# A change to a kernel

A Trainium2 kernel in raw Bass. Each change is traced through the code before it is run; then its result is given, and at the end why.

## The inputs

From the reference program:

~~~python
D_MODEL = 1024
BATCH = 1
SEQ = 1024
DEPTH = 1
NORM_EPS = 1e-6
RWKV_HEAD = 64
RWKV_HEADS = 8
RWKV_DIM = RWKV_HEADS * RWKV_HEAD
DECAY_LORA = 64
ICLR_LORA = 64
GATE_LORA = 160
GN_EPS = 64e-5
MLA_HEADS = 8
Q_LORA = 256
KV_LORA = 128
NOPE_DIM = 64
ROPE_DIM = 32
V_DIM = 64
ROPE_THETA = 10000.0
Q_BLOCK = 128
D_FF = 4 * D_MODEL
RWKV_SIZES = (RWKV_DIM, RWKV_DIM, RWKV_DIM, DECAY_LORA, ICLR_LORA, GATE_LORA)
RWKV_COLS = 3 * RWKV_DIM + DECAY_LORA + ICLR_LORA + GATE_LORA
IN_SIZES = (RWKV_COLS, Q_LORA, KV_LORA, ROPE_DIM, D_MODEL, D_MODEL)
IN_COLS = RWKV_COLS + Q_LORA + KV_LORA + ROPE_DIM + 2 * D_MODEL
kernel_name = 'hybrid_rwkv7_mla_gated_block'
_drawn_inputs = setup_inputs
def setup_inputs(seed: int = 0) -> dict:
    key = jax.random.key(seed)
    ks = jax.random.split(key, 32)
    f32 = jnp.float32
    L = DEPTH
    def nrm(k, shape, scale):
        return jax.random.normal(k, shape, f32) * scale
    def gain(k, shape):
        return 1.0 + 0.05 * jax.random.normal(k, shape, f32)
    return {
        'x': jax.random.normal(ks[0], (BATCH, SEQ, D_MODEL), f32),
        'positions': jnp.broadcast_to(jnp.arange(SEQ, dtype=jnp.int32)[None, :], (BATCH, SEQ)),
        'norm_mix': gain(ks[1], (L, D_MODEL)),
        'w_in': nrm(ks[2], (L, D_MODEL, IN_COLS), D_MODEL ** -0.5),
        'mu_shift': jax.random.uniform(ks[3], (L, RWKV_COLS), f32, 0.0, 1.0),
        'w0': jax.random.uniform(ks[4], (L, RWKV_DIM), f32, -6.0, 1.0),
        'w_up': nrm(ks[5], (L, DECAY_LORA, RWKV_DIM), 0.5 * DECAY_LORA ** -0.5),
        'a0': nrm(ks[6], (L, RWKV_DIM), 0.5),
        'a_up': nrm(ks[7], (L, ICLR_LORA, RWKV_DIM), 0.5 * ICLR_LORA ** -0.5),
        'g_up': nrm(ks[8], (L, GATE_LORA, RWKV_DIM), GATE_LORA ** -0.5),
        'k_k': 0.85 + 0.05 * jax.random.normal(ks[9], (L, RWKV_DIM), f32),
        'k_a': gain(ks[10], (L, RWKV_DIM)),
        'r_k': nrm(ks[11], (L, RWKV_HEADS, RWKV_HEAD), 0.1),
        'ln_w': gain(ks[12], (L, RWKV_DIM)),
        'ln_b': nrm(ks[13], (L, RWKV_DIM), 0.02),
        'w_o_rwkv': nrm(ks[14], (L, RWKV_DIM, D_MODEL), RWKV_DIM ** -0.5),
        'q_norm': gain(ks[15], (L, Q_LORA)),
        'w_uq': nrm(ks[16], (L, Q_LORA, MLA_HEADS * (NOPE_DIM + ROPE_DIM)), Q_LORA ** -0.5),
        'kv_norm': gain(ks[17], (L, KV_LORA)),
        'w_ukv': nrm(ks[18], (L, KV_LORA, MLA_HEADS * (NOPE_DIM + V_DIM)), KV_LORA ** -0.5),
        'w_o_mla': nrm(ks[19], (L, MLA_HEADS * V_DIM, D_MODEL), (MLA_HEADS * V_DIM) ** -0.5),
        'w_out': nrm(ks[20], (L, D_MODEL, D_MODEL), D_MODEL ** -0.5),
        'norm_ffn': gain(ks[21], (L, D_MODEL)),
        'w_ff_up': nrm(ks[22], (L, D_MODEL, D_FF), D_MODEL ** -0.5),
        'w_ff_down': nrm(ks[23], (L, D_FF, D_MODEL), D_FF ** -0.5),
        'norm_final': gain(ks[24], (D_MODEL,)),
    }
def setup_inputs(seed=0):
    import zlib
    import numpy as np
    out = dict(_drawn_inputs(seed))
    spreads = {}
    factors = {'w_up': 7.22,
     'k_k': 29.616,
     'k_a': 3.076,
     'ln_w': 17.054,
     'ln_b': 40.959,
     'q_norm': 8.0,
     'kv_norm': 8.0,
     'norm_ffn': 3.563,
     'r_k': 3.512}
    for name, (base, spread) in spreads.items():
        noise = np.random.default_rng([zlib.crc32(name.encode()), seed]).standard_normal(out[name].shape)
        drawn = base * np.exp(spread * noise) if base else spread * noise
        out[name] = jnp.asarray(drawn.astype(out[name].dtype))
    for name, factor in factors.items():
        out[name] = (out[name] * factor).astype(out[name].dtype)
    return out
~~~

## The kernel

This version passes the check below. Parts that the changes do not touch are left out, as marked.

~~~python
import numpy as np
import concourse.bass as bass
from concourse import mybir
from contextlib import ExitStack
F32, F32R, I32 = mybir.dt.float32, mybir.dt.float32r, mybir.dt.int32
ALU = mybir.AluOpType
ACT = mybir.ActivationFunctionType
AXX = mybir.AxisListType.X
P = 128
T, D, FF = 1024, 1024, 4096
NT, KD, NF = T // P, D // P, FF // P
HALF = 512
NH = 8
RH = 64
RD = NH * RH
RC = RD // P
LORA_G = 160
RWKV_COLS = 3 * RD + 64 + 64 + LORA_G
NRC = -(-RWKV_COLS // P)
# ... lines 20 to 23 left out
CH = 64
NC = T // CH
BL = 32
# ... lines 27 to 42 left out
WINDOWS = [("z", 12), ("z", 0), ("z", 4), ("z", 8), ("z", 13), ("z", 1), ("z", 5), ("z", 9), ("g", 2),
# ... lines 44 to 50 left out
def shifted(w):
    return sum(kind == "z" for kind, _ in WINDOWS[:w + 1])
def stored_gates(w):
    return sum(kind == "g" for kind, _ in WINDOWS[w % 2:w + 1:2])
TAIL = WINDOWS.index(("z", NRC - 1))
# ... lines 56 to 62 stand in the diff
        [(kind, g, j) for j in range(2) for kind in ("x", "rot")] + [(kind, g, j) for kind in ("q", "k") for j in range(NH // 2)]]
OUTS += [("v", i // 4, i) for i in range(NT)]
BANKS = (2, 6, 7, 4, 5, 3, 0, 1)
def evacuated_act(n):
    return sum(kind in "qk" or kind == "v" and j % 2 == 0 for kind, _, j in OUTS[:n + 1])
# ... lines 68 to 83 left out
        self.sem, self.base, self.n = sem, 0, 0
# ... lines 85 to 96 left out
        self.sem, self.start = sem, start
# ... lines 98 to 136 left out
def program(nc, a, out):
    ctx = ExitStack()
    top = {}
    def place(at_kb, *tensors):
        with ExitStack() as here:
            if at_kb:
                here.enter_context(nc.sbuf_tensor(f"gap{len(top)}", [P, int(at_kb * KB)], F32))
            got = [here.enter_context(nc.sbuf_tensor(n, s, t)) for n, s, t in tensors]
        used = at_kb + sum(int(np.prod(s[1:])) for _, s, _ in tensors) / KB
        top[tensors[0][0]] = used
        assert used <= 207, (tensors[0][0], used)
        return got
    def sem(name):
        return ctx.enter_context(nc.semaphore(name))
    with ctx:
# ... lines 152 to 181 left out
        oT, = place(187, ("oT", [P, 4, T], F32))
        fw_raw, fw_hi = place(179, ("fw_raw", [P, KD, P], F32), ("fw_hi", [P, KD, P], F32R))
        fz, fw_lo = place(179, ("fz", [P, T], F32)) + place(203, ("fw_lo", [P, KD, P], F32R))
        rT = vrow
# ... lines 186 to 191 stand in the diff
            ("ar", [P, RC, 2, T], F32), ("zk", [P, RC, T], F32), ("bT", [P, RC, T], F32))
        wau = cmask[:].rearrange("p a b -> p (a b)")
        lcs = rope_t[:].rearrange("p a h j -> p (a h j)")
        lst, = place(203.3125, ("lst", [P, NT * 2 * BL], F32))
# ... lines 196 to 204 stand in the diff
        vT, = place(91, ("vT", [P, NT, RC, P], F32))
        assert top["mq_even"] <= 91 and top["tt"] <= 139.3125 and top["zdif"] == 203.3125
        mq = (mq_even, mq_odd)
        cm3 = cmask[:, 0, 0:3 * CH]
        yin = place(11, ("yin_hi", [P, RC, T], F32R), ("yin_lo", [P, RC, T], F32R))
        oin = place(171.3125, ("oin_hi", [P, RC, T], F32R), ("oin_lo", [P, RC, T], F32R))
        gT, oraw = place(144, ("gT", [P, RC, T], F32)) + place(123.25, ("oraw", [P, RC, T], F32))
        wo_raw, wo_hi, wo_lo = place(107, ("wo_raw", [P, 2, 2, RC, P], F32), ("wo_hi", [P, 2, 2, RC, P], F32R),
# ... lines 213 to 221 stand in the diff
        wout_raw0, wout_raw2 = place(107, ("wout_raw0", [P, 6, D], F32)) + place(163, ("wout_raw2", [P, 2, D], F32))
# ... lines 223 to 266 left out
        h_dram = nc.dram_tensor("h_spill", [NT, P, D], F32)
        f_dram = nc.dram_tensor("f_spill", [7, NG, P, HALF], F32)
        l_dram = nc.dram_tensor("l_spill", [RC, NT * 2, P, BL], F32)
        l21_dram = nc.dram_tensor("l21_spill", [RC, 2, BL, NT * 2 * BL], F32)
        x_dram = nc.dram_tensor("x_spill", [NT * NH, 2, 2, BL, BL], F32)
# ... lines 272 to 277 stand in the diff
        ps = [ctx.enter_context(nc.psum_tensor(f"bank{i}", [P, 512], F32)) for i in range(8)]
# ... lines 279 to 290 left out
        s_wch = sem("wc_and_early_gate_hi_done")
        s_wcl = sem("wc_and_early_gate_lo_done")
# ... lines 293 to 302 left out
        s_cth = sem("cT_hi_done")
        s_ctl = sem("cT_lo_done")
# ... lines 305 to 334 left out
        s_spo = sem("o_spilled")
# ... lines 336 to 341 stand in the diff
        s_sg = sem("decay_and_iclr_sigmoids")
# ... lines 343 to 363 left out
        s_ln = sem("ln_loaded")
        s_msk = sem("chunk_masks")
        s_tn = sem("naturals_transposed")
        s_nat = sem("naturals_evacuated")
        s_pr = [sem(f"products_head{h}") for h in range(2)]
        s_m = [sem(f"products_masked_head{h}") for h in range(2)]
        s_ibm = sem("inverse_block_products")
# ... lines 371 to 374 left out
        s_twm = sem("solved_mv_product")
        s_tw = sem("solved_mv_evacuated")
        s_tam = sem("solved_a_product")
# ... lines 378 to 389 left out
        s_yn = sem("y_normed")
        s_bv = sem("bonus_made")
        s_pn = sem("y_with_bonus")
        s_ytm = sem("y_transposed")
        s_yt = sem("yT_evacuated")
        s_gup = sem("gup_loaded")
        s_gm = sem("g_product")
        s_ge = sem("g_evacuated")
        s_or = sem("o_reloaded")
        s_yg = sem("yg_product")
        s_po = sem("branches_projected")
# ... lines 401 to 434 left out
        dch, ach, pch = Chain(sem("dve_chain")), Chain(sem("act_chain")), Chain(sem("pool_chain"))
# ... lines 436 to 452 left out
        def g_bank(n):
            return (1, 3, 4, 5)[n % 4]
        def yT_bank(i):
            return 7 if i < NT - 4 else 2 * (i % 2)
        def kt(x):
            return x.rearrange("p (k t) -> p k t", t=P)
        def tr_bank(i, w):
            return 4 + 2 * (i % 2) + w
        with nc.Block() as block:
            @block.sync
            def _(sp):
# ... lines 464 to 471 left out
                def load_w(w):
                    kind, n = WINDOWS[w]
                    col = n * P + (GATE0 if kind == "g" else 0)
                    sp.dma_start(w_raw[:, w % 2], win[:, :, col:col + P]).then_inc(s_w[w % 2], 16)
                def store_chunk(w):
                    kind, n = WINDOWS[w]
                    if kind == "g":
# ... lines 479 to 490 stand in the diff
                def load_v(i0, i1):
                    for c in range(RC):
                        sp.dma_start(vT[:, i0:i1, c, :], v_dram[c].rearrange("p (i t) -> p i t", t=P)[:, i0:i1, :]).then_inc(s_v, 16)
# ... lines 494 to 500 left out
                sp.dma_start(kT[NOPE:QH, 1:NH, :], kT[NOPE:QH, 0:1, :].to_broadcast([ROPE, NH - 1, T])).then_inc(s_rd, 16)
# ... lines 502 to 517 left out
                for w in range(NW + 1):
# ... lines 519 to 565 left out
                        sp.dma_start(z_dram[:].rearrange("n c r s -> (n c) (r s)"), zt[:].rearrange("p r s -> p (r s)")).then_inc(s_xst, 16)
# ... lines 567 to 579 stand in the diff
                        sp.dma_start(wo_raw[:, b, w], wo_d[w][:, :, bass.ds(n * P, P)]).then_inc(s_x[0 + b], 16)
                def load_gates(n, b):
                    for w in range(2):
# ... lines 583 to 600 stand in the diff
                    load_gates(b, b)
                with sp.Fori(1, KD // 2) as j:
                    for b in range(2):
                        sp.wait_ge(s_ul, 3 + 2 * j + (b - 1))
                        load_wo(2 * j + b, b)
# ... lines 606 to 608 left out
                for k in range(KD):
                    if k == 4:
                        sp.wait_ge(s_po, 2 * KD)
# ... lines 612 to 618 left out
                sp.dma_start(nfb[:], a["norm_ffn"][0].rearrange("(o n) -> o n", o=1).partition_broadcast(P)).then_inc(s_nf, 16)
# ... lines 620 to 713 left out
            def _(pool):
# ... lines 715 to 781 left out
                pch(pool, nc.gpsimd.memset(statebd[:], 0.0))
                nc.gpsimd.memset(state[:, 0], 0.0).then_inc(s_st, 1)
# ... lines 784 to 790 stand in the diff
                        pool.wait_ge(s_ym, (k - 4) // 2 + 1)
                    for h in range(2):
                        r = slice(64 * h, 64 * h + 64)
                        ins = nc.gpsimd.tensor_scalar(statebd[r, k % 4, :, r], state[r, k % 2, :, :], 1.0, 0.0, ALU.mult, ALU.add)
# ... lines 795 to 798 left out
                def make_bonus(i):
                    pool.wait_ge(s_nat, RC * (i + 1))
# ... lines 801 to 828 stand in the diff
                    nc.gpsimd.tensor_tensor(b11r[:, :, sl], t2r[:, :, sl], b11r[:, :, sl], ALU.subtract).then_inc(s_tp.sem, 1)
# ... lines 830 to 838 left out
            def _(act):
                act.wait_ge(s_vec, 1)
                n = 0
                for name, rows, w in VROWS:
                    r0 = VAT[name]
                    if name == "mu":
                        src = a["mu_shift"][0, 0:rows * P].rearrange("(r w) -> r w", w=P)
# ... lines 846 to 850 left out
                    elif name == "r_k":
                        src = a["r_k"][0].rearrange("(r q) k -> r (q k)", r=rows)
                    else:
                        src = a[name][0].rearrange("(r w) -> r w", w=P)
# ... lines 855 to 972 left out
                def round_w(w):
# ... lines 974 to 976 left out
                    cols = slice(0, TW if w == TAIL else P)
                    nc.scalar.activation(w_hi[:, w % 2, :, cols], w_raw[:, w % 2, :, cols], ACT.Copy).then_inc(s_wh, 1)
                def evac_chunk(w):
                    kind, slot = WINDOWS[w][0], w % 2
                    if w == TAIL:
# ... lines 982 to 989 left out
                        nc.scalar.activation(zbuf[:, slot, HALF + 1:HALF + 1 + TQ], ps[2 * slot][:, 2:2 + TQ], ACT.Copy).then_inc(s_ze, 2)
                        return
                    for g in range(2):
                        act.wait_ge(s_pj, 2 * w + g + 1)
# ... lines 994 to 999 stand in the diff
                                             ACT.Copy if kind == "z" else ACT.Sigmoid).then_inc(s_ze, 1)
                def squash(w):
                    n = WINDOWS[w][1]
                    if n == 3 * RC:
                        act.wait_ge(s_sh, shifted(w))
                        nc.scalar.activation(zw[0:64, :], zw[0:64, :], ACT.Tanh).then_inc(s_zs, 1)
                    else:
# ... lines 1007 to 1012 stand in the diff
# ... lines 1013 to 1039 left out
                def evac_l(c):
                    if c:
                        act.wait_ge(s_ls, 48 * c)
                    for h in range(2):
                        act.wait_ge(s_lm, 2 * c + h + 1)
                        src = ps[6 + h][:].rearrange("p (i s) -> p i s", s=CH)
# ... lines 1046 to 1091 left out
                def w_evac(i, hs):
                    n = 2 * i + hs
                    act.wait_ge(s_wm, n + 1)
                    nc.scalar.activation(wv[:, n % 2, :], ps[3][:, 0:256], ACT.Copy).then_inc(s_we, 1)
                def tw_evac(i, hs):
                    n = 2 * i + hs
                    act.wait_ge(s_twm, n + 1)
                    if i >= 2:
                        act.wait_ge(s_us, 2 * (i - 1))
                    nc.scalar.activation(taw[:, i % 2, hs * 256:(hs + 1) * 256], ps[3][:, 256:512], ACT.Copy).then_inc(s_tw, 1)
                def tat_evac(i):
                    act.wait_ge(s_tam, i + 1)
                    for m, src in enumerate((ps[4][:, 0:256], ps[6][:, 256:512])):
                        nc.scalar.activation(tat[:, i % 2, m], src.rearrange("p (c t) -> p c t", t=CH), ACT.Copy).then_inc(s_tat, 1)
                def square_y(i):
# ... lines 1107 to 1109 left out
                    nc.scalar.activation(ysq[:], yc[:, i % 3, :], ACT.Square).then_inc(s_ysq, 1)
                def root_y(i):
                    act.wait_ge(s_yv, i + 1)
                    nc.scalar.activation(small[:, 48:56], small[:, 40:48], ACT.Sqrt).then_inc(s_yr, 1)
# ... lines 1114 to 1127 stand in the diff
                        evac_y(i - 3)
# ... lines 1129 to 1132 left out
                    if j < NT:
                        nat_evac(j, 3)
# ... lines 1135 to 1148 stand in the diff
                    if po is not None:
                        act.wait_ge(s_po, po)
                    nc.scalar.activation(wo_hi[:, b], wo_raw[:, b], ACT.Copy).then_inc(s_uh, 1)
# ... lines 1152 to 1182 stand in the diff
                round_wo(0, 64, 2)
                merged_hi(1, 2)
                with act.Fori(1, KD // 2 - 1) as j:
                    round_wo(1, 32 * j + 32, 4 * j)
# ... lines 1187 to 1197 left out
                act.wait_ge(s_po, 2 * KD)
# ... lines 1199 to 1201 left out
                nc.scalar.activation(mg[0][:, KD - 1, HALF:T], mtmp[:, 1, :], ACT.Copy).then_inc(s_mgh, 1)
# ... lines 1203 to 1215 left out
                def rows_high(i):
                    if i < 4:
                        sl = slice(i * P, (i + 1) * P)
                        for w, raw in ((0, b11r), (1, b21r)):
                            act.wait_ge(*s_hT(2 * i + w + 1))
                            src = kt(ps[tr_bank(i, w)][:])
# ... lines 1222 to 1238 left out
                def round_up(n):
                    w, g = UP_ORDER[n]
                    if w == "A22":
                        act.wait_ge(*s_ub[g % 2](16 * (g // 2 + 1)))
                        src = up_b[g % 2][:, 4:8, :]
                    elif w in wsum:
                        act.wait_ge(*s_ws(4 * g + ("S1", "S2", "S3", "S4").index(w) + 1))
                        src = wsum[w][:]
                    else:
                        act.wait_ge(*s_ua[g % 2](16 * (g // 2 + 1)))
                        src = up_a[g % 2][:, 0:4, :] if w == "A11" else up_a[g % 2][:, 4:8, :]
# ... lines 1250 to 1378 left out
            def _(dve):
# ... lines 1380 to 1628 left out
                def evac_l(c):
                    if c:
                        dve.wait_ge(s_ls, 48 * c)
                    for h in range(2):
                        dve.wait_ge(s_lm, 2 * c + h + 1)
                        src = ps[6 + h][:].rearrange("p (i s) -> p i s", s=CH)
# ... lines 1635 to 1638 left out
                def inverse_first(c):
                    dve.wait_ge(s_ibm, c + 1)
                    nc.vector.tensor_copy(xg[CH:CH + BL, 16 * c:16 * c + 16, :],
                                          ps[4 + c][CH:CH + BL, :].rearrange("p (n t) -> p n t", t=BL)).then_inc(s_ibd, 1)
                def inverse_second(c):
                    dve.wait_ge(s_ibm, RC + c + 1)
                    nc.vector.tensor_copy(tt[CH:CH + BL, 16 * c:16 * c + 16, BL:CH],
                                          ps[4 + c][CH:CH + BL, :].rearrange("p (n t) -> p n t", t=BL)).then_inc(s_ibd, 1)
                def invert(r0, r1):
# ... lines 1648 to 1650 left out
                    for r in range(r0, r1):
                        cols, rows = r + 1, BL - 1 - r
# ... lines 1653 to 1655 left out
                        dch(dve, nc.vector.tensor_tensor(prod, lp[:, :, r + 1:BL, r].unsqueeze(2).to_broadcast(shape),
                                                         xs[:, :, 0:cols, r:r + 1].to_broadcast(shape), ALU.mult))
                        ins = nc.vector.tensor_tensor(later, later, prod, ALU.add)
                        if r < BL - 2:
                            dch(dve, ins)
# ... lines 1661 to 1666 stand in the diff
                    if w == 1:
# ... lines 1668 to 1685 left out
                    for c in range(RC):
# ... lines 1687 to 1689 left out
                        if step == 5:
# ... lines 1691 to 1696 stand in the diff
                        for c in range(RC):
# ... lines 1698 to 1700 left out
                def mask(i, hs):
                    for h in range(2):
# ... lines 1703 to 1705 left out
                        nc.vector.tensor_tensor(mq[h][:, i % 3, 2 * hs:2 * hs + 2].rearrange("p c w t -> p c (w t)"),
                                                ps[1 + h][:, 0:384].rearrange("p (c q) -> p c q", c=2),
                                                cm3.unsqueeze(1).to_broadcast([P, 2, 3 * CH]), ALU.mult).then_inc(s_m[h], 1)
# ... lines 1709 to 1727 left out
                def y_center(i):
# ... lines 1729 to 1734 left out
                    nc.vector.tensor_tensor(yc[:, i % 3, :].rearrange("p (h v) -> p h v", v=RH), y3,
                                            small[:, 32:40].unsqueeze(2).to_broadcast([P, NH, RH]), ALU.subtract).then_inc(s_yc, 1)
                def y_var(i):
                    dve.wait_ge(s_ysq, i + 1)
                    nc.vector.tensor_reduce(small[:, 56:64], ysq[:].rearrange("p (h v) -> p h v", v=RH), AXX, ALU.add).then_inc(s_ysr, 1)
                    dve.wait_ge(s_ysr, i + 1)
                    nc.vector.tensor_scalar(small[:, 40:48], small[:, 56:64], 1.0 / RH, GN_EPS, ALU.mult, ALU.add).then_inc(s_yv, 1)
                def y_scale(i):
                    dve.wait_ge(s_yr, i + 1)
# ... lines 1744 to 1749 stand in the diff
                for i in range(-1, NT):
# ... lines 1751 to 1757 left out
                    if i >= 0:
# ... lines 1759 to 1804 stand in the diff
                def merge(n, b, loads, m0, between=None):
                    for g in range(2):
                        sl = slice(g * HALF, (g + 1) * HALF)
                        dve.wait_ge(s_po, m0 + (g + 1))
                        if isinstance(n, int) and n == 1:
                            dve.wait_ge(s_zs, 4)
# ... lines 1811 to 2109 left out
            def _(pe):
# ... lines 2111 to 2518 left out
                def transpose_y(i):
                    pe.wait_ge(s_pn, i + 1)
                    if i < NT - 4:
                        pe.wait_ge(s_yc, i + 2)
                        if i:
                            pe.wait_ge(s_yt, i)
                    else:
                        pe.wait_ge(s_yt, i - 1)
                        pe.wait_ge(s_nat, RC * NT)
                        for h in range(2):
                            pe.wait_ge(s_m[h], 2 * NT)
                    for c in range(RC):
                        ins = nc.tensor.transpose(ps[yT_bank(i)][:, c * P:(c + 1) * P], yc[:, i % 3, c * P:(c + 1) * P], ident[:])
                    ins.then_inc(s_ytm, 1)
# ... lines 2533 to 2574 left out
                u_product(2 * NT - 1)
# ... lines 2576 to 2598 stand in the diff
                    return ins
                def branches(b, wol, mt):
                    pe.wait_ge(s_ul, 3 + wol)
                    for g in range(2):
                        pe.wait_ge(s_mt, mt + (g + 1))
                        branch(b, g, 1)
                        branch(b, g, 0).then_inc(s_po, 1)
                pe.wait_ge(s_wcl, KD + 3 + RC)
                pe.wait_ge(s_yc, NT)
                for b in range(2):
                    pe.wait_ge(s_ul, 3 + b + 1)
                    for g in range(2):
                        if b == 0:
                            pe.wait_ge(s_ge, 5 + g)
# ... lines 2613 to 2624 stand in the diff
# ... lines 2625 to 2667 left out
                def product(w, n, bank, place=None):
                    hi, lo = split[place or w]
# ... lines 2670 to 2775 left out
~~~

## The check

Each version is built for the chip and then run in the instruction-level simulator with its race detector on. The run must end, and the outputs must be finite and agree with the reference within bounds. A version can fail by a data race, a semaphore race, a deadlock, NaN or inf, wrong values, a read of memory that it has not written, or a refusal by the build. The simulator fills memory that was never written with NaN and refuses most reads of bytes that still belong to an earlier tile.

## Change 1, to the kernel above

~~~diff
--- before.py
+++ after.py
@@ -56,7 +56,7 @@
 TW, TQ = RWKV_COLS % P, T // 4
 TAIL_STORES = P // TW
 def stored_late(w):
-    return sum(TAIL_STORES if m == NRC - 1 else 1 for kind, m in WINDOWS[:w] if kind == "z" and m > 3 * RC)
+    return sum(2 * TAIL_STORES if m == NRC - 1 else 2 for kind, m in WINDOWS[:w] if kind == "z" and m > 3 * RC)
 G_STORES = stored_late(NW)
 TABLES = 4
 OUTS = [o for g in range(2) for o in
@@ -186,6 +186,7 @@
         rb, = place(155, ("rb", [P, 4, T], F32))
         w_hi, w_lo, w_raw = place(75, ("w_hi", [P, 2, KD, P], F32R), ("w_lo", [P, 2, KD, P], F32R), ("w_raw", [P, 2, KD, P], F32))
         zbuf, = place(99, ("zbuf", [P, 2, T + 1], F32))
+        zhigh, zlow = place(99, ("zhigh", [P, 2, T + 1], F32R)) + place(107.25, ("zlow", [P, T], F32R))
         zdif, zw, iclr, kk, rn, cum, einv, edec, ar, zk, bT = place(
             107.25, ("zdif", [P, T], F32), ("zw", [P, T], F32), ("iclr", [P, T], F32), ("kk", [P, T], F32),
             ("rn", [P, T], F32), ("cum", [P, T], F32), ("einv", [P, T], F32), ("edec", [P, NC, CH + 1], F32),
@@ -196,9 +197,9 @@
         lp, xs, xprod, zt = place(111.25, ("lp", [P, 2, BL, BL], F32), ("xs", [P, 2, BL, BL], F32), ("xprod", [P, 2, 256], F32),
                                   ("zt", [P, BL, BL], F32))
         tt, zl, xg = place(107.25, ("tt", [P, NT * NH, CH], F32), ("zl", [P, NT * NH, BL], F32), ("xg", [P, NT * NH, BL], F32))
-        (mq_even, mq_odd, yc, ysq, lnw, lnb, nat, taw, tat, statebd, state, stmp, usb, wv) = place(
-            11, ("mq_even", [P, 3, RC, 3, CH], F32), ("mq_odd", [P, 3, RC, 3, CH], F32), ("yc", [P, 3, RD], F32), ("ysq", [P, RD], F32),
-            ("lnw", [P, RD], F32), ("lnb", [P, RD], F32), ("nat", [P, 3, RC, 4, P], F32),
+        (mq_even, mq_odd, ysq, lnw, lnb, nat, yc, taw, tat, statebd, state, stmp, usb, wv) = place(
+            11, ("mq_even", [P, 3, RC, 3, CH], F32), ("mq_odd", [P, 3, RC, 3, CH], F32), ("ysq", [P, RD], F32),
+            ("lnw", [P, RD], F32), ("lnb", [P, RD], F32), ("nat", [P, 3, RC, 4, P], F32), ("yc", [P, 3, RD], F32),
             ("taw", [P, 2, RD], F32), ("tat", [P, 2, 2, RC, CH], F32),
             ("statebd", [P, 4, RC, P], F32), ("state", [P, 2, RC, RH], F32), ("stmp", [P, RC, RH], F32),
             ("usb", [P, 2, RD], F32), ("wv", [P, 2, 256], F32))
@@ -213,9 +214,16 @@
                                      ("wo_lo", [P, 2, 2, RC, P], F32R))
         mg = place(75, ("mg_hi", [P, KD, T], F32R)) + place(131, ("mg_lo", [P, KD, T], F32R))
         sgate0, mtmp = place(43, ("sgate0", [P, 2, T], F32), ("mtmp", [P, 2, HALF], F32))
-        sg2, sgate1 = place(57, ("sg2", [P, 2, T], F32), ("sgate1", [P, 2, T], F32))
+        sgate1, = place(65, ("sgate1", [P, 2, T], F32))
+        sg_in, sg_r = place(51, ("sg_in", [P, 2, T], F32)) + place(51, ("sg", [P, 2, T], F32R))
+        sgt_in, sgt_r = place(139.3125, ("sgt_in", [P, T], F32)) + place(139.3125, ("sgt", [P, T], F32R))
+        bonus_last, = place(163.3125, ("bonus_last", [P, 2, RD], F32))
         sgate = (sgate0, sgate1)
-        gup0, gup1 = place(203.3125, ("gup0", [P, RD], F32)) + place(88, ("gup1", [P, RD], F32))
+        gup0, gup0_lo = place(203.3125, ("gup0", [P, RD], F32)) + place(203.3125, ("gup0_lo", [P, RD], F32R))
+        gup0_hi, gup0_last = place(205.3125, ("gup0_hi", [P, RD - P], F32R)) + place(90, ("gup0_last", [P, P], F32R))
+        gupt_in, gupt = place(5.25, ("gupt_in", [P, RD], F32)) + place(5.25, ("gupt", [P, RD], F32R))
+        gupt_hi, = place(123.25, ("gupt_hi", [P, RD], F32R))
+        NS3 = 3 * TW
         wout, = place(11, ("wout", [P, 2 * KD, D], F32R))
         wout_hi = [wout[:, n, :] for n in (11, 1, 2, 3, 4, 5, 6, 7)]
         wout_lo = [wout[:, n, :] for n in (12, 9, 10, 8, 0, 13, 14, 15)]
@@ -272,6 +280,7 @@
         z_dram = nc.dram_tensor("z_spill", [NT * NH, 2, BL, BL], F32)
         v_dram = nc.dram_tensor("v_spill", [RC, P, T], F32)
         g_dram = nc.dram_tensor("g_spill", [P, 2, T], F32)
+        gt_dram = nc.dram_tensor("g_tail_spill", [2, TW, T], F32)
         r_dram = nc.dram_tensor("r_spill", [NT, NH, P], F32)
         o_dram = nc.dram_tensor("o_spill", [P, 4, T], F32)
         gate_dram = nc.dram_tensor("gate_spill", [2 * KD, P, T], F32)
@@ -336,6 +345,8 @@
         s_spv = sem("v_spilled")
         s_spg = sem("g_spilled")
         s_zs = sem("tanh_and_late_sigmoids")
+        s_zh = sem("late_sigmoids_and_gup_hi_done")
+        s_zl = sem("late_sigmoids_and_gup_lo_done")
         s_gs = [sem(f"gates_slot{b}_stored") for b in range(2)]
         s_wau = sem("wau_loaded")
         s_pre = sem("w_and_a_projected")
@@ -479,12 +490,14 @@
                         sp.wait_ge(s_ze, 2 * w + 2)
                         sp.dma_start(gate_dram[n], zbuf[:, w % 2, 1:T + 1]).then_inc(s_gs[w % 2], 16)
                     elif n == NRC - 2:
-                        sp.wait_ge(s_zs, 2)
-                        sp.dma_start(g_dram[:, 0, :], zdif[:]).then_inc(s_spg, 16)
+                        sp.wait_ge(s_zl, 1)
+                        sp.dma_start(g_dram[:, 0, :], zbuf[:, w % 2, 1:T + 1]).then_inc(s_spg, 16)
+                        sp.dma_start(g_dram[:, 1, :], zdif[:]).then_inc(s_spg, 16)
                     elif n == NRC - 1:
-                        sp.wait_ge(s_zs, 3)
+                        sp.wait_ge(s_zl, 2)
                         for q in range(TAIL_STORES):
-                            sp.dma_start(g_dram[0:TW, 1, q * TQ:(q + 1) * TQ], zdif[q * TW:(q + 1) * TW, 0:TQ]).then_inc(s_spg, 16)
+                            for m, src in enumerate((zbuf[q * TW:(q + 1) * TW, w % 2, 1:TQ + 1], zdif[q * TW:(q + 1) * TW, 0:TQ])):
+                                sp.dma_start(gt_dram[m, :, q * TQ:(q + 1) * TQ], src).then_inc(s_spg, 16)
                     elif 2 * RC <= n < 3 * RC:
                         sp.wait_ge(s_sh, shifted(w))
                         sp.dma_start(v_dram[n - 2 * RC], zdif[:]).then_inc(s_spv, 16)
@@ -567,13 +580,16 @@
                     if w == NW - 1:
                         sp.wait_ge(s_wl, NW)
                         sp.wait_ge(s_spv, 16 * RC)
+                        sp.wait_ge(s_ibm, RC)
                         load_v(0, NT // 2)
                 sp.wait_ge(s_pj, 2 * NW)
-                sp.dma_start(lnw[:], a["ln_w"][0:1, :].partition_broadcast(P)).then_inc(s_ln, 16)
-                sp.dma_start(lnb[:], a["ln_b"][0:1, :].partition_broadcast(P)).then_inc(s_ln, 16)
+                sp.wait_ge(s_ibm, 2 * RC)
                 sp.wait_ge(s_gs[0], 16 * stored_gates(NW - 1 - (NW - 1) % 2))
                 sp.wait_ge(s_gs[1], 16 * stored_gates(NW - 1 - NW % 2))
                 load_v(NT // 2, NT)
+                sp.wait_ge(s_tam, 1)
+                sp.dma_start(lnw[:], a["ln_w"][0:1, :].partition_broadcast(P)).then_inc(s_ln, 16)
+                sp.dma_start(lnb[:], a["ln_b"][0:1, :].partition_broadcast(P)).then_inc(s_ln, 16)
                 wo_d = [a[n][0].rearrange("(k p) n -> p k n", p=P) for n in ("w_o_rwkv", "w_o_mla")]
                 def load_wo(n, b):
                     for w in range(2):
@@ -583,18 +599,21 @@
                         sp.dma_start(sgate[b][:, w, :], gate_dram[bass.ds(n + w * KD, 1)].rearrange("o p t -> p (o t)")).then_inc(s_x[2 + b], 16)
                 sp.wait_ge(s_iba, 2 * RC)
                 sp.wait_ge(s_ibd, 2 * RC)
+                sp.dma_start(gup0[:], a["g_up"][0][0:P, :]).then_inc(s_gup, 16)
+                for r in range(3):
+                    sp.dma_start(gupt_in[r * TW:(r + 1) * TW, :], a["g_up"][0][P:LORA_G, :]).then_inc(s_gup, 16)
+                sp.wait_ge(s_tam, 2)
+                sp.wait_ge(s_zl, 3)
                 sp.dma_start(oraw[:], o_dram[:]).then_inc(s_or, 16)
-                sp.wait_ge(s_tam, NT)
-                sp.dma_start(gup0[:], a["g_up"][0][0:P, :]).then_inc(s_gup, 16)
                 sp.wait_ge(s_twm, 2 * NT)
-                sp.dma_start(gup1[0:LORA_G - P, :], a["g_up"][0][P:LORA_G, :]).then_inc(s_gup, 16)
                 for b in range(2):
                     load_wo(b, b)
                 sp.wait_ge(s_ym, NT - 2)
                 sp.wait_ge(s_bv, NT - 2)
                 sp.wait_ge(s_spg, 16 * G_STORES)
-                sp.dma_start(sg2[:, 0, :], g_dram[:, 0, :]).then_inc(s_gup, 16)
-                sp.dma_start(sg2[0:TW, 1, :], g_dram[0:TW, 1, :]).then_inc(s_gup, 16)
+                sp.dma_start(sg_in[:], g_dram[:]).then_inc(s_gup, 16)
+                for r, m in enumerate((0, 0, 1)):
+                    sp.dma_start(sgt_in[r * TW:(r + 1) * TW, :], gt_dram[m]).then_inc(s_gup, 16)
                 sp.wait_ge(s_ym, NT)
                 sp.wait_ge(s_bv, NT)
                 for b in range(2):
@@ -784,7 +803,8 @@
                 pool.wait_ge(s_st, 1)
                 pool.wait_ge(s_ln, 32)
                 pool.wait_ge(s_ls, 48 * RC)
-                bonus = rope_t[:].rearrange("p a h j -> p (a h j)")
+                def bonus(i):
+                    return bonus_last[:, i - (NT - 2), :] if i >= NT - 2 else rope_t[:].rearrange("p a h j -> p (a h j)")
                 def spread_state(k):
                     pool.wait_ge(s_st, k + 1)
                     if k >= 4:
@@ -801,28 +821,31 @@
                     for c in range(RC):
                         for h in range(2):
                             v0 = slice(h * RH, (h + 1) * RH)
-                            ins = nc.gpsimd.tensor_scalar(bonus[:, c * P + h * RH:c * P + (h + 1) * RH], nat[:, i % 3, c, 3, v0],
+                            ins = nc.gpsimd.tensor_scalar(bonus(i)[:, c * P + h * RH:c * P + (h + 1) * RH], nat[:, i % 3, c, 3, v0],
                                                           sbon[:, i, c, h:h + 1], 0.0, ALU.mult, ALU.add)
-                    ins.then_inc(s_bv, 1)
+                    pch(pool, ins)
+                    nc.gpsimd.tensor_tensor(bonus(i), bonus(i), lnb[:], ALU.add).then_inc(s_bv, 1)
                     pool.wait_ge(s_bv, i + 1)
-                    pch(pool, nc.gpsimd.tensor_tensor(bonus, bonus, lnb[:], ALU.add))
                 def finish_y(i):
                     y = yc[:, i % 3, :]
                     pool.wait_ge(s_yn, i + 1)
                     pch(pool, nc.gpsimd.tensor_tensor(y, y, lnw[:], ALU.mult))
-                    nc.gpsimd.tensor_tensor(y, y, bonus, ALU.add).then_inc(s_pn, 1)
+                    nc.gpsimd.tensor_tensor(y, y, bonus(i), ALU.add).then_inc(s_pn, 1)
                     pool.wait_ge(s_pn, i + 1)
                 for i in range(NT):
                     spread_state(2 * i + 1)
+                    if i == NT - 1:
+                        pool.wait_ge(s_nat, RC * NT)
+                        for h in range(2):
+                            pool.wait_ge(s_m[h], 2 * NT)
+                        make_bonus(NT - 2)
+                        make_bonus(NT - 1)
                     if i >= 2:
                         finish_y(i - 2)
-                    if i >= 1:
+                    if 1 <= i < NT - 1:
                         make_bonus(i - 1)
                     if i + 1 < NT:
                         spread_state(2 * i + 2)
-                finish_y(NT - 2)
-                make_bonus(NT - 1)
-                finish_y(NT - 1)
                 for j in range(3):
                     sl = slice(j * P, (j + 1) * P)
                     pool.wait_ge(*s_ts(2 * j + 2))
@@ -994,6 +1017,8 @@
                         if g == 0 and w >= 2:
                             if WINDOWS[w - 2][0] == "z":
                                 act.wait_ge(s_sh, shifted(w - 2))
+                                if WINDOWS[w - 2][1] > 3 * RC:
+                                    act.wait_ge(s_spg, 16 * stored_late(w - 1))
                             else:
                                 act.wait_ge(s_gs[slot], 16 * stored_gates(w - 2))
                         nc.scalar.activation(zbuf[:, slot, 1 + g * HALF:1 + (g + 1) * HALF], ps[2 * slot + g][:],
@@ -1007,6 +1032,8 @@
                         act.wait_ge(s_sh, shifted(w))
                         cols = slice(0, TQ if w == TAIL else T)
                         nc.scalar.activation(zdif[:, cols], zdif[:, cols], ACT.Sigmoid).then_inc(s_zs, 1)
+                        act.wait_ge(s_zs, n - (NRC - 2) + 2)
+                        nc.scalar.activation(zhigh[:, w % 2, 1:1 + cols.stop], zdif[:, cols], ACT.Copy).then_inc(s_zh, 1)
                 def sigmoids(c):
                     col = lambda name: vcol[:, VAT[name] + c:VAT[name] + c + 1]
                     for g in range(2):
@@ -1114,14 +1141,35 @@
                 def evac_y(i):
                     act.wait_ge(s_ytm, i + 1)
                     nc.scalar.activation(vT[:, i, :, :], ps[yT_bank(i)][:].rearrange("p (c t) -> p c t", t=P), ACT.Copy).then_inc(s_yt, 1)
+                def o_high(c):
+                    act.wait_ge(s_or, 16)
+                    if c == 0:
+                        act.wait_ge(s_tam, NT)
+                    nc.scalar.activation(oin[0][:, c, :], oraw[:, c, :], ACT.Copy).then_inc(s_wch, 1)
+                def round_gup(n):
+                    if n == 0:
+                        act.wait_ge(s_gup, 64)
+                        nc.scalar.activation(gupt_hi[TW:2 * TW, :], gupt_in[TW:2 * TW, :], ACT.Copy).then_inc(s_zh, 1)
+                    elif n == 1:
+                        nc.scalar.activation(gup0_hi[:], gup0[:, 0:RD - P], ACT.Copy)
+                        nc.scalar.activation(gup0_last[:], gup0[:, RD - P:RD], ACT.Copy).then_inc(s_zh, 1)
+                    else:
+                        nc.scalar.activation(gupt[0:TW, :], gupt_in[0:TW, :], ACT.Copy)
+                        nc.scalar.activation(gupt[2 * TW:NS3, :], gupt_in[2 * TW:NS3, :], ACT.Copy).then_inc(s_zh, 1)
                 for i in range(-1, NT):
                     j = i + 1
                     if j < NT:
                         nat_evac(j, 0)
                         nat_evac(j, 1)
                         w_evac(j, 0)
+                    if i == NT - 1:
+                        o_high(0)
+                        o_high(1)
                     if i >= 2:
                         square_y(i - 2)
+                    if i == NT - 1:
+                        o_high(2)
+                        o_high(3)
                     if j < NT:
                         nat_evac(j, 2)
                     if i >= 3:
@@ -1135,14 +1183,11 @@
                         w_evac(j, 1)
                         tat_evac(j)
                         tw_evac(j, 1)
-                def o_high(c):
-                    act.wait_ge(s_or, 16)
-                    if c == 0:
-                        act.wait_ge(s_tam, NT)
-                    nc.scalar.activation(oin[0][:, c, :], oraw[:, c, :], ACT.Copy).then_inc(s_wch, 1)
+                    if 0 <= i < 3:
+                        round_gup(i)
                 def g_evac(n):
                     act.wait_ge(s_gm, n + 1)
-                    c, g = n // 2, n % 2
+                    c, g = n % RC, n // RC
                     nc.scalar.activation(gT[:, c, g * HALF:(g + 1) * HALF], ps[g_bank(n)][:], ACT.Copy).then_inc(s_ge, 1)
                 def round_wo(b, loads, po):
                     act.wait_ge(s_x[0 + b], 16 + loads)
@@ -1152,31 +1197,34 @@
                 def merged_hi(n, m0):
                     for g in range(2):
                         act.wait_ge(s_mt, m0 + (g + 1))
-                        act.wait_ge(s_ctl, 6 + RC)
+                        act.wait_ge(s_ctl, 6 + 2 * RC)
                         nc.scalar.activation(mg[0][:, bass.ds(n, 1), g * HALF:(g + 1) * HALF], mtmp[:, g, :], ACT.Copy).then_inc(s_mgh, 1)
-                o_high(0)
+                def gated_high(g, c):
+                    act.wait_ge(s_yg, RC * g + c + 1)
+                    sl = slice(g * HALF, (g + 1) * HALF)
+                    nc.scalar.activation(kt(yin[0][:, c, sl]), vT[:, 4 * g:4 * g + 4, c, :], ACT.Copy).then_inc(s_cth, 1)
+                round_wo(0, 32, None)
+                round_wo(1, 32, None)
                 square_y(NT - 2)
-                o_high(1)
+                g_evac(0)
                 root_y(NT - 2)
+                g_evac(1)
                 square_y(NT - 1)
-                g_evac(0)
-                o_high(2)
+                g_evac(2)
+                g_evac(3)
+                evac_y(NT - 3)
+                g_evac(4)
                 root_y(NT - 1)
-                g_evac(1)
-                o_high(3)
-                evac_y(NT - 3)
-                round_wo(0, 32, None)
-                g_evac(2)
-                round_wo(1, 32, None)
-                for n in range(3, 6):
+                for n in range(5, 2 * RC):
                     g_evac(n)
                 evac_y(NT - 2)
-                for n in range(6, 2 * RC):
-                    g_evac(n)
+                gated_high(0, 0)
+                gated_high(0, 1)
                 evac_y(NT - 1)
+                gated_high(0, 2)
+                gated_high(0, 3)
                 for c in range(RC):
-                    act.wait_ge(s_yg, c + 1)
-                    nc.scalar.activation(yin[0][:, c, :].rearrange("p (i t) -> p i t", t=P), vT[:, :, c, :], ACT.Copy).then_inc(s_cth, 1)
+                    gated_high(1, c)
                 act.wait_ge(s_x[2 + 1], 16 + 32)
                 nc.scalar.activation(sgate[1][:, 0, :], sgate[1][:, 0, :], ACT.Sigmoid).then_inc(s_zs, 1)
                 merged_hi(0, 0)
@@ -1661,6 +1709,12 @@
                     if r1 == BL - 1:
                         dch(dve, ins)
                         nc.vector.tensor_copy(zt[:], xs[:, 0].rearrange("p s t -> p t s")).then_inc(s_xd, 1)
+                def late_low(w):
+                    n = WINDOWS[w][1] - (NRC - 2)
+                    cols = TQ if w == TAIL else T
+                    dve.wait_ge(s_zh, n + 1)
+                    nc.vector.tensor_tensor(zlow[:, 0:cols], zdif[:, 0:cols], zhigh[:, w % 2, 1:1 + cols].bitcast(F32),
+                                            ALU.subtract).then_inc(s_zl, 1)
                 rest_w(0)
                 dve.wait_ge(s_z0, 2)
                 for w in range(NW + 1):
@@ -1691,6 +1745,8 @@
                             take_bonus(c)
                         if step == 6:
                             evac_l(c)
+                    if w >= 1 and WINDOWS[w - 1][0] == "z" and WINDOWS[w - 1][1] > 3 * RC:
+                        late_low(w - 1)
                     if 0 <= w - INV_FIRST < 5:
                         invert(*INV_ROUNDS[w - INV_FIRST:w - INV_FIRST + 2])
                     if w == NW:
@@ -1744,6 +1800,24 @@
                     inv_root(small[:, 64:72], small[:, 48:56], small[:, 40:48], small[:, 72:80])
                     y = yc[:, i % 3, :].rearrange("p (h v) -> p h v", v=RH)
                     nc.vector.tensor_tensor(y, y, small[:, 64:72].unsqueeze(2).to_broadcast([P, NH, RH]), ALU.mult).then_inc(s_yn, 1)
+                def finish_y(i):
+                    dve.wait_ge(s_yn, i + 1)
+                    dve.wait_ge(s_pn, i)
+                    dve.wait_ge(s_bv, i + 1)
+                    dch(dve, nc.vector.tensor_tensor(yc[:, i % 3, :], yc[:, i % 3, :], lnw[:], ALU.mult))
+                    nc.vector.tensor_tensor(yc[:, i % 3, :], yc[:, i % 3, :], bonus_last[:, i - (NT - 2), :], ALU.add).then_inc(s_pn, 1)
+                def o_low(c):
+                    dve.wait_ge(s_wch, KD + 3 + c + 1)
+                    nc.vector.tensor_tensor(oin[1][:, c, :], oraw[:, c, :], oin[0][:, c, :].bitcast(F32), ALU.subtract).then_inc(s_wcl, 1)
+                def gup_low(n):
+                    dve.wait_ge(s_zh, 2 + n + 1)
+                    if n == 0:
+                        nc.vector.tensor_tensor(gupt[TW:2 * TW, :], gupt_in[TW:2 * TW, :], gupt_hi[TW:2 * TW, :].bitcast(F32),
+                                                ALU.subtract).then_inc(s_zl, 1)
+                    else:
+                        nc.vector.tensor_tensor(gup0_lo[:, 0:RD - P], gup0[:, 0:RD - P], gup0_hi[:].bitcast(F32), ALU.subtract)
+                        nc.vector.tensor_tensor(gup0_lo[:, RD - P:RD], gup0[:, RD - P:RD], gup0_last[:].bitcast(F32),
+                                                ALU.subtract).then_inc(s_zl, 1)
                 dve.wait_ge(s_msk, 1)
                 dve.wait_ge(s_gs[0], 16 * stored_gates(NW - 1 - (NW - 1) % 2))
                 dve.wait_ge(s_gs[1], 16 * stored_gates(NW - 1 - NW % 2))
@@ -1759,46 +1833,51 @@
                         state_update(2 * i)
                     if j < NT:
                         mask(j, 1)
+                    if i == NT - 1:
+                        o_low(0)
+                        o_low(1)
                     if i >= 0:
                         u_add(2 * i + 1)
                     if i >= 2:
                         y_var(i - 2)
                     if j < NT and i >= 0:
                         state_update(2 * i + 1)
+                    if i == NT - 1:
+                        o_low(2)
                     if i >= 2:
                         y_scale(i - 2)
-                def o_low(c):
-                    dve.wait_ge(s_wch, KD + 3 + c + 1)
-                    nc.vector.tensor_tensor(oin[1][:, c, :], oraw[:, c, :], oin[0][:, c, :].bitcast(F32), ALU.subtract).then_inc(s_wcl, 1)
+                    if 1 <= i < 3:
+                        gup_low(i - 1)
                 def rest_wo(b, woh):
                     dve.wait_ge(s_uh, 3 + woh)
                     nc.vector.tensor_tensor(wo_lo[:, b], wo_raw[:, b], wo_hi[:, b].bitcast(F32), ALU.subtract).then_inc(s_ul, 1)
-                def y_gated(c):
-                    dve.wait_ge(s_ge, 2 * c + 2)
-                    nc.vector.tensor_tensor(vT[:, :, c, :], vT[:, :, c, :], gT[:, c, :].rearrange("p (i t) -> p i t", t=P),
+                def y_gated(g, c):
+                    dve.wait_ge(s_ge, RC * g + c + 1)
+                    dve.wait_ge(s_yt, NT // 2 * (g + 1))
+                    nc.vector.tensor_tensor(vT[:, 4 * g:4 * g + 4, c, :], vT[:, 4 * g:4 * g + 4, c, :], kt(gT[:, c, g * HALF:(g + 1) * HALF]),
                                             ALU.mult).then_inc(s_yg, 1)
-                def y_low(c):
-                    dve.wait_ge(s_cth, 6 + c + 1)
-                    nc.vector.tensor_tensor(yin[1][:, c, :].rearrange("p (i t) -> p i t", t=P), vT[:, :, c, :],
-                                            yin[0][:, c, :].bitcast(F32).rearrange("p (i t) -> p i t", t=P), ALU.subtract).then_inc(s_ctl, 1)
+                def y_low(g, c):
+                    sl = slice(g * HALF, (g + 1) * HALF)
+                    dve.wait_ge(s_cth, 6 + RC * g + c + 1)
+                    nc.vector.tensor_tensor(kt(yin[1][:, c, sl]), vT[:, 4 * g:4 * g + 4, c, :], kt(yin[0][:, c, sl].bitcast(F32)),
+                                            ALU.subtract).then_inc(s_ctl, 1)
+                o_low(3)
                 y_center(NT - 2)
-                o_low(0)
+                rest_wo(0, 1)
                 y_var(NT - 2)
                 y_center(NT - 1)
                 y_scale(NT - 2)
+                finish_y(NT - 2)
                 y_var(NT - 1)
-                o_low(1)
                 y_scale(NT - 1)
-                o_low(2)
-                o_low(3)
-                rest_wo(0, 1)
+                finish_y(NT - 1)
                 rest_wo(1, 2)
-                dve.wait_ge(s_yt, NT)
-                y_gated(0)
-                for c in range(1, RC):
-                    y_gated(c)
-                    y_low(c - 1)
-                y_low(RC - 1)
+                for g in range(2):
+                    y_gated(g, 0)
+                    for c in range(1, RC):
+                        y_gated(g, c)
+                        y_low(g, c - 1)
+                    y_low(g, RC - 1)
                 def rest_out(k):
                     dve.wait_ge(s_wh, NW + k + 1)
                     nc.vector.tensor_tensor(wout_lo[k], wout_raw[k], wout_hi[k].bitcast(F32), ALU.subtract).then_inc(s_wl, 1)
@@ -2576,23 +2655,27 @@
                 y_product(NT - 2, 2, RC)
                 transpose_y(NT - 4)
                 y_product(NT - 1, 0, RC)
-                pe.wait_ge(s_gup, 64)
+                pe.wait_ge(s_gup, 128)
+                pe.wait_ge(s_zh, 5)
+                pe.wait_ge(s_zl, 4)
                 for n in range(2 * RC):
-                    c, sl = n // 2, slice((n % 2) * HALF, (n % 2 + 1) * HALF)
-                    if n == 2:
+                    c, sl = n % RC, slice((n // RC) * HALF, (n // RC + 1) * HALF)
+                    hi = gup0_hi[:, c * P:(c + 1) * P] if c < RC - 1 else gup0_last[:]
+                    lo = gup0_lo[:, c * P:(c + 1) * P]
+                    if n == RC:
                         transpose_y(NT - 3)
-                    if n == 6:
-                        transpose_y(NT - 2)
                     if n >= 4:
                         pe.wait_ge(s_ge, n - 3)
-                    nc.tensor.matmul(ps[g_bank(n)][:], gup0[:, c * P:(c + 1) * P], sg2[:, 0, sl], start=True, stop=False)
-                    nc.tensor.matmul(ps[g_bank(n)][:], gup1[0:LORA_G - P, c * P:(c + 1) * P], sg2[0:LORA_G - P, 1, sl],
+                    nc.tensor.matmul(ps[g_bank(n)][:], hi, sg_r[:, 0, sl], start=True, stop=False)
+                    nc.tensor.matmul(ps[g_bank(n)][:], lo, sg_r[:, 0, sl], start=False, stop=False)
+                    nc.tensor.matmul(ps[g_bank(n)][:], hi, sg_r[:, 1, sl], start=False, stop=False)
+                    nc.tensor.matmul(ps[g_bank(n)][:], gupt[0:NS3, c * P:(c + 1) * P], sgt_r[0:NS3, sl],
                                      start=False, stop=True).then_inc(s_gm, 1)
-                def branch(b, g, w, first=False):
+                def branch(b, g, w, first=None):
                     src, sl = (yin, oin)[w], slice(g * HALF, (g + 1) * HALF)
                     for k in range(RC):
-                        if first:
-                            pe.wait_ge(s_ctl, 6 + k + 1)
+                        if first is not None:
+                            pe.wait_ge(s_ctl, 6 + RC * first + k + 1)
                         for m, (st, mv_) in enumerate(((wo_hi, src[0]), (wo_lo, src[0]), (wo_hi, src[1]))):
                             ins = nc.tensor.matmul(ps[4 * b + 2 * g + w][:], st[:, b, w, k, :], mv_[:, k, sl],
                                                    start=(k == 0 and m == 0), stop=(k == RC - 1 and m == 2))
@@ -2613,12 +2696,12 @@
                         elif g == 0:
                             pe.wait_ge(s_ge, 2 * RC)
                         branch(b, g, 1)
-                    if b == 0:
-                        transpose_y(NT - 1)
+                        if g == 0:
+                            transpose_y(NT - 2 + b)
                 pe.wait_ge(s_yt, NT)
                 for b in range(2):
                     for g in range(2):
-                        branch(b, g, 0, b == g == 0).then_inc(s_po, 1)
+                        branch(b, g, 0, g if b == 0 else None).then_inc(s_po, 1)
                 with pe.Fori(1, KD // 2) as j:
                     branches(0, 2 * j + 1, 4 * j - 4)
                     branches(1, 2 * j + 2, 4 * j - 2)
~~~

### Trace

1. Hunks, in order.
 - `stored_late` doubles.
 - `zhigh`/`zlow` are laid over `zbuf`/`zdif`.
 - `yc` moves behind `nat`.
 - `sg_in`/`sg_r`, `sgt_*`, `bonus_last` and the `gup*` tensors replace `sg2` and `gup1`.
 - `gt_dram`, `s_zh` and `s_zl` are new.
 - SP: late chunks are stored as high and low parts; v and ln loads move; gup and g loads are recounted.
 - Pool: `bonus(i)` is new and the last two `finish_y` leave.
 - ACT: a store wait joins `evac_chunk`; squash makes `zhigh`; `round_gup`, early `o_high` and half-wise `gated_high` appear.
 - DVE: `late_low`, `finish_y`, `gup_low` and half-wise `y_gated`/`y_low`.
 - PE: F32R g products; transpose 6 moves into the branch loop, and transpose 7 moves within it.

2. Layout from 11 KiB:
 - mq_even 11-20, mq_odd 20-29, ysq 29-31, lnw 31-33, lnb 33-35.
 - nat 35-59 (slots 35-43, 43-51, 51-59), yc 59-65, taw 65-69, tat 69-73.
 - statebd 73-81, state 81-83, stmp 83-84, usb 84-88, wv 88-90.

 The assertion `top["mq_even"] <= 91` holds. `gup0_last` is 90-90.5, below vT at 91. `gup0_hi` starts at 205.3125 and takes 384*4 bytes, ending at 206.8125, under 207.

3. Late sigmoid arithmetic. NRC=15, so n=13 and n=14 are late, TW=32 and TAIL_STORES=4. `s_zs` is 1 after the tanh, then 2 and 3; the wait `n - (NRC - 2) + 2` asks for 2 and 3. `s_zh` becomes 1 and 2, `late_low` waits for those values, and `s_zl` becomes 1 and 2. Stores: 2 for n=13 and 4*2=8 for n=14, so G_STORES=10, as `stored_late` gives.

4. Can `zhigh` destroy bytes the shift still reads? Squash first waits `s_sh, shifted(w)`. Can the slot be refilled before its store? Evacuation w waits `16 * stored_late(w - 1)`. For w=6, window 4 is n=13 and the wait is 32, met only by its two stores. The TAIL branch lacks that wait, but the printed window list puts TAIL at 9 or later, so its slot predecessor is not index 4. Column 0 of zbuf is untouched.

5. Does `late_low(w - 1)` run before the next shift rewrites zdif? The DVE loop runs to NW inclusive and acts on WINDOWS[w-1], which points to shifting w-1 in trip w; the shift line itself is left out. SP now waits for DVE where it waited for ACT. Whether an earlier step of that DVE trip needs a later SP load cannot be read here. The same limit applies to `s_ibm, RC` at w=NW-1: the SP loads of that area are left out. The SP code printed between the loop and the old `s_iba`/`s_ibd` waits holds no inverse load. A cycle is possible but not shown.

6. gup counts. gup0 gives 16 and three gupt loads give 48, making the 64 that `round_gup(0)` awaits. sg_in adds 16 and sgt adds 48: 128, as PE waits. `s_zh` runs 3, 4, 5 and `s_zl` 3, 4. `gup_low(0)` in DVE trip 1 needs `round_gup(0)` at the end of ACT trip 0, so no cycle appears. `gupt_hi` (123.25-125.25) lies over zl, whose readers have ended by `s_iba`/`s_ibd` 2*RC. oraw overwrites it only after `s_zl` 3, when the subtraction has read it.

7. Product algebra. gupt rows are hi, lo, hi; sgt rows are hi, hi, lo. With K=96 this gives hi·hi + lo·hi + hi·lo. The main part has the same three terms. All outputs are 512 fp32, one bank. `gup_low(0)` stays on partitions 32-63 for all operands, so its two SBUF inputs share a quadrant. gupt_in at 5.25 lies in a region whose placement is left out; whether it meets rope_t cannot be settled.

8. Is F32R reading of DMA-filled bytes sound? `sg_r` has no writer under its own name; SP writes sg_in at the same bytes. The values are rounded, since zhigh and zlow were written as F32R and the DMA keeps fp32 bits. The Trainium skill does not state a builder check on this, so a refusal is not shown.

9. sgt_in at 139.3125-143.3125. The place list puts edec's end at 139.3125, so this is ar[:, 0, 0, :]. bonus_last at 163.3125-167.3125 is ar[:, 3, 0, :]. Both are index 0, by name the `a` part, used for products, masks and the solved-a product. SP loads sgt after `s_twm, 2 * NT`. Pool writes bonus_last after `s_nat, RC * NT` and `s_m` 2*NT on both heads. If index 0 were r, y_product(6) and (7) would read overwritten data, but the name and the matching choice of both overlays speak against it.

10. sg_in (51-59) is nat slot 2, last used by i=5; the load waits `s_ym` 6 and `s_bv` 6, the waits the old overlay had for the same slot. mtmp (51-55) lies on it, but merge waits `s_po`, behind the g products on PE, where matmuls complete in order.

11. Pool: bonuses 0-5 come in trips 1-6, 6 and 7 in trip 7, so `s_bv` reaches 8. finish_y(5) still reads rope_t, which bonuses 6 and 7 do not touch. DVE `finish_y(6)` waits `s_yn` 7, `s_pn` 6, `s_bv` 7; `finish_y(7)` waits 8, 7, 8. The increments of `s_pn` are thus ordered across two engines.

12. Tail deadlock check.
 - PE after y_product(7): g 0-3, transpose 5 (`s_pn` 6, `s_yt` 4), g 4-7.
 - ACT takes g_evac 0-3, evac_y(5), g_evac(4), root_y(7).
 - DVE reaches `y_scale(7)`, then finish_y(7) and rest_wo(1,2).
 - branch(0,0,1) needs `s_ul` 4 and `s_ge` 5. transpose 6 into bank 0 needs `s_yt` 5, so evac 4 has emptied it. transpose 7 into bank 2 needs `s_yt` 6, so evac 5 has.
 - ACT `gated_high(0, 1)` needs `s_yg` 2, which DVE gives before it waits `s_cth` 7; that is already given. evac_y(7) follows.
 
 The order advances. Branch banks 1, 3, 5 are freed by `s_ge` 5, 6, 8.

13. Half-wise gating: n=RC*g+c matches `c, g = n % RC, n // RC`. `s_yt` 4 and 8 cover each half. yin (11-43) may now be written before transpose 7; yc is at 59-65, outside. yin_lo covers lnw and lnb, read before by DVE finish_y or closed by `s_bv` 8 and `s_pn` 6. `s_ctl` ends at 6+2*RC, as merged_hi waits.

14. wo_lo (123-131) overlaps oraw's first two chunks: after `o_low(0)` and `o_low(1)` and before `rest_wo(0, 1)`, DVE waits for its own `s_ysr` in `y_var(NT - 3)`, and each o_low waits for its o_high. Bonus bytes meet wout_raw2 (163-171); its load's wait is left out.

15. Weighing: no certain fault emerges. The riskiest new access is SP's load of sgt_in over ar while late chunks are still running; `sp.wait_ge(s_twm, 2 * NT)` closes it with index 0 as `a`. What remains is the unseen SP/DVE order around `s_zl` and `s_ibm`, the 5.25 placement, and the F32R view of DMA data. The forecast is a pass.

Verdict before the run: it passes the check (chance of passing: 71 in 100).

### Result

The version read memory that it had not written, or went out of bounds.

~~~text
RuntimeError: Attempt to read data for sbuf tensor zbuf (id: 88) accessed memory that's potentially conflicting with
  - zhigh (line 144, 
~~~

## Trying a fix

The message, cut after `zhigh (line 144,`, says that a read named `zbuf` met bytes last written as `zhigh`; id 88 is zbuf's. `squash` writes `zhigh[:, w % 2, 1:1 + cols.stop]` after the shift, `late_low` writes `zlow`, and SP, after `s_zl` 1 or 2, stores both parts as `zbuf` and `zdif`. The ordering holds, but the names are not the owners. The change's late-store block for n=13 set it off, and the one for n=14 has the same mismatch. They must read zhigh and zlow with a float32 view, as `late_low` reads zhigh. The same slip follows at the g product: DMAs write `sg_in` and `sgt_in`, but the matmuls read `sg_r` and `sgt_r`, which nothing writes. A ScalarE copy between them, as `round_gup` has, supplies F32R writers; a DMA into F32R would be a cast, which SP cannot do.

~~~diff
--- before.py
+++ after.py
@@ -492,11 +492,11 @@
                     elif n == NRC - 2:
                         sp.wait_ge(s_zl, 1)
-                        sp.dma_start(g_dram[:, 0, :], zbuf[:, w % 2, 1:T + 1]).then_inc(s_spg, 16)
-                        sp.dma_start(g_dram[:, 1, :], zdif[:]).then_inc(s_spg, 16)
+                        sp.dma_start(g_dram[:, 0, :], zhigh[:, w % 2, 1:T + 1].bitcast(F32)).then_inc(s_spg, 16)
+                        sp.dma_start(g_dram[:, 1, :], zlow[:].bitcast(F32)).then_inc(s_spg, 16)
                     elif n == NRC - 1:
                         sp.wait_ge(s_zl, 2)
                         for q in range(TAIL_STORES):
-                            for m, src in enumerate((zbuf[q * TW:(q + 1) * TW, w % 2, 1:TQ + 1], zdif[q * TW:(q + 1) * TW, 0:TQ])):
-                                sp.dma_start(gt_dram[m, :, q * TQ:(q + 1) * TQ], src).then_inc(s_spg, 16)
+                            for m, src in enumerate((zhigh[q * TW:(q + 1) * TW, w % 2, 1:TQ + 1], zlow[q * TW:(q + 1) * TW, 0:TQ])):
+                                sp.dma_start(gt_dram[m, :, q * TQ:(q + 1) * TQ], src.bitcast(F32)).then_inc(s_spg, 16)
                     elif 2 * RC <= n < 3 * RC:
                         sp.wait_ge(s_sh, shifted(w))
@@ -1206,4 +1206,7 @@
                 round_wo(0, 32, None)
                 round_wo(1, 32, None)
+                act.wait_ge(s_gup, 128)
+                nc.scalar.activation(sg_r[:], sg_in[:], ACT.Copy)
+                nc.scalar.activation(sgt_r[0:NS3, :], sgt_in[0:NS3, :], ACT.Copy).then_inc(s_zh, 1)
                 square_y(NT - 2)
                 g_evac(0)
@@ -2657,5 +2660,5 @@
                 y_product(NT - 1, 0, RC)
                 pe.wait_ge(s_gup, 128)
-                pe.wait_ge(s_zh, 5)
+                pe.wait_ge(s_zh, 6)
                 pe.wait_ge(s_zl, 4)
                 for n in range(2 * RC):
~~~

Every late store now reads through the name that wrote the bytes, and every F32R g operand has an F32R writer. The copies raise `s_zh` to 6, which PE awaits. Their loads need `s_twm` 16, `s_ym` 6 and `s_bv` 6, none of which depends on ScalarE work after its loop, so no cycle is added. Re-rounding should keep the rounded values. Risks remain: the placement at 5.25, the left-out SP and DVE order around `s_zl` and `s_ibm`, and in-place copies across names. A pass is somewhat more likely than not. Chance of passing: 66 in 100.

The patched version passed the check.

The run confirms that the late stores and the g operands now pass, though no hunk was tested alone and the patched version was not run on a chip. For the stores the patch changes names and views only, so it quiets the check. The two copies restate values that were rounded before, so for the g operands too the patch should change only what the check sees, not what the matmuls compute. ScalarE now waits for `s_gup` 128 before `square_y(NT - 2)`.

## Why change 1 failed

The rule comes from the check as stated: most reads of bytes that still belong to an earlier tile are refused, so an equal address and a correct wait do not suffice. Before the change the late sigmoid was written and stored as `zdif`, and `sg2` was both the target of the load and the operand of the matmul.

For the stores only the checker objects. The addresses are the same, both types are four bytes wide, and `s_zl` follows `s_zh`, so a chip would read the intended parts (not run).

The trace in hindsight. Step 3 recounted the stores, and step 4 asked only whether `zhigh` destroys bytes and whether the slot is refilled too soon. Neither asked under which name SP reads. The placement `zhigh, zlow = place(99, ...)` beside `sp.dma_start(g_dram[:, 0, :], zbuf[:, w % 2, 1:T + 1])` showed the mismatch.

Step 8 came closest: it said "`sg_r` has no writer under its own name". It then turned to rounding and the builder, and let the point go. By the stated check that was likely a second fault, though the first run stopped before reaching it and no run tested it alone. The patched version does not have it.

Step 15 was false where it said that "no certain fault emerges": the late stores read zhigh's bytes as `zbuf`, in lines that the diff prints, and its list of what remained left them out.

The counts of ten late stores and `s_gup` 128 hold on recount. The patched version keeps them and raises only `s_zh`, from 5 to 6.

To carry over. When a change lays a tensor over an existing one, of the same type or another, list for each read, DMA sources and matmul operands included, the name under which those bytes were last written. Under this checker the same address with correct semaphores is not enough.
